# A change to a kernel

A Trainium2 kernel in Tile for eight cores. Each change is traced through the code before it is run; then its result is given, and at the end why.

## The inputs

From the reference program:

~~~python
D_MODEL = 1024
BATCH = 1
SEQ = 1024
DEPTH = 1
N_META = 16
CHUNK = 128
PAD = CHUNK - N_META
HEAD_DIM = 64
SB_HEADS = 4
SB_W = SB_HEADS * HEAD_DIM
SSD_HEADS = 8
SSD_W = SSD_HEADS * HEAD_DIM
SSD_GROUPS = 2
SSD_STATE = 128
SSD_CONV = 4
SSD_CONV_DIM = SSD_W + 2 * SSD_GROUPS * SSD_STATE
HG_HEADS = 4
HG_DK = 64
HG_DV = 64
HG_W = HG_HEADS * HG_DV
D_MIX = SB_W + SSD_W + HG_W
D_FF = 4 * D_MODEL
EPS = 1e-6
TINY = 1e-30
IN_SIZES = (SB_W, SB_W, SB_W,
            SSD_W, SSD_W, SSD_GROUPS * SSD_STATE, SSD_GROUPS * SSD_STATE, SSD_HEADS,
            HG_HEADS * HG_DK, HG_HEADS * HG_DK, HG_W, HG_W)
D_IN = 3 * SB_W + 2 * SSD_W + 2 * SSD_GROUPS * SSD_STATE + SSD_HEADS + 2 * HG_HEADS * HG_DK + 2 * HG_W
kernel_name = 'hymba_sb_ssd_hgrn2_block'
_first_inputs = setup_float32
_narrow_inputs = setup_float32
~~~

The reference program's inputs, by name, type and shape, before any split over the cores:

~~~text
x: bfloat16 [1, 1024, 1024]
meta_tokens: bfloat16 [16, 1024]
hg_lb_logits: bfloat16 [1, 256]
norm_mix_w: bfloat16 [1, 1024]
w_in: bfloat16 [1, 1024, 3336]
sb_q_norm: bfloat16 [1, 64]
sb_k_norm: bfloat16 [1, 64]
sb_out_norm: bfloat16 [1, 4, 64]
ssd_conv_w: bfloat16 [1, 4, 1024]
ssd_conv_b: bfloat16 [1, 1024]
ssd_dt_bias: bfloat16 [1, 8]
ssd_A_log: bfloat16 [1, 8]
ssd_D: bfloat16 [1, 8]
ssd_norm_w: bfloat16 [1, 2, 256]
hg_out_norm: bfloat16 [1, 4, 64]
w_out: bfloat16 [1, 1024, 1024]
norm_mlp_w: bfloat16 [1, 1024]
w_up: bfloat16 [1, 1024, 4096]
w_down: bfloat16 [1, 4096, 1024]
~~~

## The kernel

This version passes the check below. Parts that the changes do not touch are left out, as marked.

~~~python
import ml_dtypes
import numpy as np
import concourse.bass as bass
from concourse import mybir
from concourse.replica_groups import get_cc_xor_peer_info
F32 = mybir.dt.float32
BF = mybir.dt.bfloat16
ACT = mybir.ActivationFunctionType
ALU = mybir.AluOpType
AX = mybir.AxisListType
GROUPS = [list(range(8))]
EPS = 1e-6
NEG = -1e30
NT = 147
OWN = 19
LOG_TINY = 69.07755278982137
NUP = 4
HG_LEVELS = [64, 32, 16, 8, 4, 2, 1]
LOG_EXP = "natural_log_exp_and_others"
# ... lines 20 to 57 left out
def _body(tc, ins, outs):
    nc = tc.nc
    out = outs[0]
    V, A, G, T, SY = nc.vector, nc.scalar, nc.gpsimd, nc.tensor, nc.sync
    with tc.sbuf_pool(name="sb", bufs=1) as sb, tc.psum_pool(name="ps", bufs=1) as pp:
# ... lines 63 to 66 left out
        S = maker(sb)
        pe = tc.sbuf_pool(name="early", bufs=1)
        SE = maker(pe.__enter__())
        def P(shape, dt=F32):
            return pp.tile(shape, dt, name="bank", tag="bank", bufs=5)
        def X(shape, dt=F32):
            return pp.tile(shape, dt, name="aux", tag="aux", bufs=3)
# ... lines 74 to 91 left out
        hgbuf = S([128, 3072], F32, "hgbuf")
# ... lines 93 to 97 left out
        A.dma_start(out=ht[:], in_=head_d[:, :])
        ident, blk, mean_ = ht[:, 0:128], ht[:, 128:256], ht[:, 256:384]
        A.preload_act_table_set(LOG_EXP)
        nw = SE([16, 128], BF, "nw")
        G.dma_start(out=nw[0:8, :], in_=ins["norm_mix_w"][0].rearrange("(t p) -> t p", p=128))
        G.dma_start(out=nw[8:16, :], in_=ins["norm_mlp_w"][0].rearrange("(t p) -> t p", p=128))
        x2 = SE([19, 1024], BF, "x2")
        G.dma_start(out=x2[0:16, :], in_=ins["meta_tokens"][:, :])
        small = SE([34, 128], BF, "small")
        G.dma_start(out=small[32:33, :].rearrange("o (a b) -> o a b", a=2), in_=ins["sb_q_norm"][:, :].unsqueeze(1).to_broadcast([1, 2, 64]))
        G.dma_start(out=small[33:34, :].rearrange("o (a b) -> o a b", a=2), in_=ins["sb_k_norm"][:, :].unsqueeze(1).to_broadcast([1, 2, 64]))
        G.dma_start(out=small[0:32, :], in_=ins["ssd_conv_w"][0].rearrange("j (t p) -> (j t) p", p=128))
        cb8 = SE([128, 128], BF, "cb8")
        V.memset(cb8[:], 0.0)
        G.dma_start(out=cb8[0:8, :], in_=ins["ssd_conv_b"][0].rearrange("(t p) -> t p", p=128))
        b8 = S([128, 24], BF, "b8")
        G.dma_start(out=b8[:, 0:8], in_=ins["ssd_dt_bias"][0:1, :].to_broadcast([128, 8]))
        G.dma_start(out=b8[:, 8:16], in_=ins["ssd_A_log"][0:1, :].to_broadcast([128, 8]))
        G.dma_start(out=b8[:, 16:24], in_=ins["ssd_D"][0:1, :].to_broadcast([128, 8]))
# ... lines 117 to 125 left out
        cc = S([128, 32], F32, "cc")
        def load_w(t, c0, n, ks):
            for k in ks:
                SY.dma_start(out=t[:, k, :], in_=w_in[0, k * 128 : (k + 1) * 128, c0 : c0 + n])
        tf = S([128, f32cat.shape[1]], F32, "tf")
        tab = S([128, cat.shape[1]], BF, "tab")
# ... lines 132 to 136 left out
        SY.dma_start(out=cc[:], in_=core_d[bass.ds(pid, 1), :].to_broadcast([128, 32]))
        triu, onesf = tf[:, 0:128], tf[:, 128:256]
        reset10 = tf[:, 256:336]
# ... lines 140 to 142 left out
        for k, v in parts.items():
            pos[k] = tab[:, o : o + v.shape[1]]
            o += v.shape[1]
# ... lines 146 to 149 left out
        nssd = S([128, 512], BF, "nssd")
        nhg = S([128, 256], BF, "nhg")
        wo = S([128, 8, 1024], BF, "wo")
        def load_up(tile, g):
            for k in range(0, 8, 2):
                SY.dma_start(out=tile[:, k : k + 2, :], in_=ins["w_up"][0, k * 128 : (k + 2) * 128, g * 512 : (g + 1) * 512].rearrange("(k p) n -> p k n", p=128))
        wup = {}
        for g in range(NUP):
            wup[g] = S([128, 8, 512], BF, "wup%d" % g)
        def load_later():
            for k in range(0, 8, 2):
# ... lines 161 to 167 stand in the diff
            A.activation(dst, src, ACT.Ln, bias=eps[0 : src.shape[0], :], scale=scale)
            A.activation(dst, dst, ACT.Exp, scale=-0.5)
        diag = SE([128, 8, 4, 128], BF, "diag")
        zt = diag[:, 0].rearrange("p a b -> p (a b)")
        V.memset(zt, 0.0)
        def warm(n):
            pz_ = P([128, 512])
            for _ in range(n):
                T.matmul(pz_[:], lhsT=zt[:, 0:128], rhs=zt, start=True, stop=True)
        warm(8)
        dtr = S([128, 16], F32, "dtr")
# ... lines 179 to 193 stand in the diff
        V.tensor_copy(out=nwc[:], in_=pt[:])
        pxo = [X([128, 4, 128], BF) for _ in range(2)]
        for k in range(8):
            T.transpose(pxo[k // 4][:, k % 4, :], xo[:, k * 128 : (k + 1) * 128], ident)
        pxm = X([128, 8, 19])
        for k in range(8):
            T.matmul(pxm[:, k, :], lhsT=x2[:, k * 128 : (k + 1) * 128], rhs=sel[:], start=True, stop=True, skip_group_check=True)
        warm(2)
        orow = S([128, 1024], BF, "orow")
        msr = S([128, 2], F32, "msr")
        V.memset(msr[:], 1.0)
        V.scalar_tensor_tensor(out=orow[:], in0=xo[:], scalar=1.0, in1=xo[:], op0=ALU.mult, op1=ALU.mult, accum_out=msr[:, 0:1])
# ... lines 206 to 208 left out
        V.tensor_tensor(out=ym[:], in0=pxm[:], in1=nwc[:, 0:8].unsqueeze(2).to_broadcast([128, 8, 19]), op=ALU.mult)
        V.scalar_tensor_tensor(out=orow[0:19, :], in0=x2[:], scalar=1.0, in1=x2[:], op0=ALU.mult, op1=ALU.mult, accum_out=msr[0:19, 1:2])
        A.activation(xh[:, 0, OWN:NT], pxo[0][:, 0, :], ACT.Copy, scale=nwc[:, 0:1])
        A.activation(xh[:, 1, OWN:NT], pxo[0][:, 1, :], ACT.Copy, scale=nwc[:, 1:2])
        A.activation(xh[:, :, 0:OWN], ym[:], ACT.Copy)
        for k in range(2, 8):
            A.activation(xh[:, k, OWN:NT], pxo[k // 4][:, k % 4, :], ACT.Copy, scale=nwc[:, k : k + 1])
        mrh = S([128, 2], BF, "mrh")
        mrl = S([128, 2], BF, "mrl")
        rsqrt(msr[:], msr[:], 1.0 / 1024)
        for k in range(8):
            V.scalar_tensor_tensor(out=xl[:, k, OWN:NT], in0=pxo[k // 4][:, k % 4, :], scalar=nwc[:, k : k + 1], in1=xh[:, k, OWN:NT], op0=ALU.mult, op1=ALU.subtract)
            if k == 0:
                V.tensor_tensor(out=xl[:, :, 0:OWN], in0=ym[:], in1=xh[:, :, 0:OWN], op=ALU.subtract)
            if k == 3:
                V.tensor_copy(out=mrh[:], in_=msr[:])
                V.tensor_tensor(out=mrl[:], in0=msr[:], in1=mrh[:], op=ALU.subtract)
# ... lines 226 to 234 left out
        def proj_pass(ps, c0, lo_col, src, ts=(0, 1)):
            for t in ts:
                for k in range(8):
                    w = wqkv[:, k, c0 + t * 128 : c0 + (t + 1) * 128]
                    T.matmul(ps[:, t, :], lhsT=w, rhs=src[:, k, lo_col:NT], start=(k == 0 and t == 0 and src is xh), stop=(k == 7 and src is xl), skip_group_check=True)
        def scale_rows(ps, lo_col, name):
            n = NT - lo_col
            nrm = SE([128, 2, n], F32, "n" + name)
            V.tensor_tensor(out=nrm[:], in0=ps[:], in1=rbc[:, lo_col:NT].unsqueeze(1).to_broadcast([128, 2, n]), op=ALU.mult)
# ... lines 244 to 260 left out
        pt = P([128, 34], BF)
        T.transpose(pt[:], small[:], ident[0:34, 0:34])
        cols = S([128, 34], F32, "cols")
        V.tensor_copy(out=cols[:], in_=pt[:])
# ... lines 265 to 275 left out
        V.tensor_tensor(out=xn[:, :, 0:OWN], in0=ym[:], in1=rbc[:, 0:OWN].unsqueeze(1).to_broadcast([128, 8, OWN]), op=ALU.mult)
        rk = head_rsqrt(sqk, NT)
        proj_pass(pqr, 0, OWN, xl)
        V.scalar_tensor_tensor(out=nk[:], in0=nk[:], scalar=cols[:, 33:34], in1=rk, op0=ALU.mult, op1=ALU.mult)
        V.tensor_copy(out=mk[:, :, 0, :], in_=nk[:, :, OWN:NT])
        V.tensor_tensor(out=mk[:, :, 1, :], in0=nk[:, :, OWN:NT], in1=mk[:, :, 0, :], op=ALU.subtract)
        def row_proj(ps, w, c0, n, own=True):
# ... lines 283 to 289 left out
        every = S([128, 8, 768], BF, "every")
        with tc.collective(replica_groups=GROUPS, shared_outs=[every[:]], sems=2) as co:
            co.remote_dma_broadcast_einops(every[:, :, 0:512], mine[:, 0:512], remote_sem=co.sems[0], repeat="R p f -> S p R f")
# ... lines 293 to 297 left out
            co.remote_dma_broadcast_einops(every[:, :, 512:768], mine[:, 512:768], remote_sem=co.sems[1], repeat="R p f -> S p R f")
# ... lines 299 to 302 left out
            co.wait_inc(co.sems[0], 16, acquire=[every[:, :, 0:512]])
            co.wait_inc(co.sems[1], 16, acquire=[every[:, :, 512:768]])
# ... lines 305 to 307 left out
        V.tensor_scalar(out=qwc[:], in0=cols[:, 32:33], scalar1=0.125, scalar2=None, op0=ALU.mult)
        V.tensor_copy(out=km[:, :, 0, :], in_=nk[:, :, 0:16])
        V.tensor_tensor(out=km[:, :, 1, :], in0=nk[:, :, 0:16], in1=km[:, :, 0, :], op=ALU.subtract)
        rq = head_rsqrt(sqq, 128)
        V.scalar_tensor_tensor(out=nq[:], in0=nq[:], scalar=qwc[:], in1=rq, op0=ALU.mult, op1=ALU.mult)
        V.tensor_copy(out=qh[:], in_=nq[:])
        V.tensor_tensor(out=ql[:], in0=nq[:], in1=qh[:], op=ALU.subtract)
# ... lines 315 to 321 left out
        V.tensor_scalar(out=cb8[:], in0=cb8[:], scalar1=0.5, scalar2=None, op0=ALU.mult)
# ... lines 323 to 329 left out
        def d_step(k):
            st, sp_ = k == 0, k == 7
# ... lines 332 to 342 left out
        def z_pair(slots, out_aps, biases, n, diag_mask=False):
# ... lines 344 to 348 left out
            for si, kap in enumerate(slots):
                for hp in range(2):
                    for khl, qt in ((0, qh), (1, qh), (0, ql)):
                        for par, z in ((0, za), (1, zb)):
                            r0, r1 = par * 64, par * 64 + 64
                            first = khl == 0 and qt is qh and not diag_mask
                            T.matmul(z[:, si, hp, :], lhsT=kap[r0:r1, hp, khl, :], rhs=qt[r0:r1, hp, :], start=first, stop=(qt is ql), skip_group_check=diag_mask)
            for si in range(len(slots)):
                for par, z in ((0, za), (1, zb)):
                    kw = {} if biases[si] is None else dict(bias=biases[si])
                    A.activation(out_aps[si][:, par * 256 : par * 256 + 256].rearrange("p (a b) -> p a b", a=2), z[:, si], ACT.Softplus, **kw)
        ek = every[:, :, 0:512].rearrange("p r (a b c) -> p r a b c", a=2, b=2)
        def z_slots(s0, s1):
            z_pair([ek[:, s] for s in range(s0, s1)], [sp[:, s, :] for s in range(s0, s1)], [cc[:, 2 + s : 3 + s] for s in range(s0, s1)], 128)
# ... lines 363 to 367 left out
        V.tensor_tensor(out=dtr[:, 0:8], in0=pdt[:, 0:8], in1=b8[:, 0:8], op=ALU.add)
        V.tensor_tensor(out=dtr[0:16, 8:16], in0=pdm[0:16, :], in1=b8[0:16, 0:8], op=ALU.add)
# ... lines 370 to 372 left out
        A.activation(nl[:], pf[:], ACT.Softplus, scale=-1.0)
        graw = SE([128, 256], F32, "graw")
        V.tensor_copy(out=graw[:], in_=pg)
        vim = S([16, 256], BF, "vim")
        A.activation(vim[:], pim[0:16, :], ACT.Copy)
        dt, dtm = dt2[:, 0:8], dt2[0:16, 8:16]
        pa = S([128, 8], F32, "pa")
        V.tensor_tensor(out=pa[:], in0=dt, in1=aneg[:], op=ALU.mult)
        pam = S([16, 8], F32, "pam")
        V.tensor_tensor(out=pam[:], in0=dtm, in1=aneg[0:16, :], op=ALU.mult)
        nah = S([128, 8], BF, "nah")
        V.tensor_scalar(out=nah[:], in0=pa[:], scalar1=-1.0, scalar2=None, op0=ALU.mult)
        nal = S([128, 8], BF, "nal")
        V.scalar_tensor_tensor(out=nal[:], in0=pa[:], scalar=-1.0, in1=nah[:], op0=ALU.mult, op1=ALU.subtract)
        vi = S([128, 256], BF, "vi")
        V.tensor_copy(out=vi[:], in_=pi)
        qraw = SE([128, 2, 128], F32, "qraw")
        V.tensor_copy(out=qraw[:], in_=pq[:])
        spf = S([128, 2, NT], F32, "spf")
        V.tensor_tensor(out=spf[:], in0=pf[:], in1=nl[:], op=ALU.add)
        kg = S([128, 2, NT], BF, "kg")
        G.tensor_scalar(out=nsb[:], in0=nsb[:], scalar1=-1.0, scalar2=None, op0=ALU.mult)
        G.tensor_scalar(out=nssd[:], in0=nssd[:], scalar1=0.5, scalar2=None, op0=ALU.mult)
        G.tensor_scalar(out=nhg[:], in0=nhg[:], scalar1=0.25, scalar2=None, op0=ALU.mult)
        make_diag(G, (3,))
        qg = S([128, 2, 2, 128], BF, "qg")
        G.memset(qg[:], 0.0)
        dec = [S([128, 4, 128], F32, "dec%d" % g) for g in range(2)]
        def decay_matrix(g):
            sgm = X([128, 4, 128])
            T.matmul(sgm[:], lhsT=ident, rhs=neg.unsqueeze(1).to_broadcast([128, 4, 128]), start=True, stop=False, skip_group_check=True)
            for j in range(4):
                h = g * 4 + j
# ... lines 406 to 419 stand in the diff
        T.matmul(pc[0:16, 24:32], lhsT=onesf[0:16, 0:16], rhs=pam[:], start=True, stop=True)
        cn = S([128, 2, 128], F32, "cn")
        V.tensor_scalar(out=nl[:], in0=nl[:], scalar1=LOG_TINY, scalar2=None, op0=ALU.min)
        for t in range(2):
            V.tensor_tensor_scan(out=cn[:, t, :], data0=onesf, data1=nl[:, t, OWN:NT], initial=0.0, op0=ALU.mult, op1=ALU.add)
        cm = S([128, 2, 16], F32, "cm")
        for t in range(2):
            V.tensor_tensor_scan(out=cm[:, t, :], data0=onesf[:, 0:16], data1=nl[:, t, 0:16], initial=0.0, op0=ALU.mult, op1=ALU.add)
        acs = S([128, 16], F32, "acs")
        V.tensor_copy(out=acs[:], in_=pc[:, 0:16])
        acm = S([16, 16], F32, "acm")
        V.tensor_copy(out=acm[:], in_=pc[0:16, 16:32])
        wend = S([128, 8], F32, "wend")
        V.tensor_tensor(out=wend[:], in0=acs[:, 0:8], in1=acs[:, 8:16], op=ALU.subtract)
        wendm = S([16, 8], F32, "wendm")
        V.tensor_tensor(out=wendm[:], in0=acm[:, 0:8], in1=acm[:, 8:16], op=ALU.subtract)
# ... lines 436 to 443 stand in the diff
        for n, b in enumerate(HG_LEVELS):
            cv = cnf.rearrange("p (m c) -> p m c", c=2 * b)
            dv = dl[:, n, :].rearrange("p (m c) -> p m c", c=2 * b)
            nb = 256 // (2 * b)
            mid = cv[:, :, b - 1 : b].to_broadcast([128, nb, b])
# ... lines 449 to 454 stand in the diff
        ee = SE([128, 2, 144], BF, "ee")
        A.activation(ee[:], de[:], ACT.Exp, scale=-1.0)
# ... lines 457 to 462 stand in the diff
        sg = S([128, 256], F32, "sg")
        A.activation(sg[:], graw[:], ACT.Tanh, scale=0.5)
        ea = S([128, 8], F32, "ea")
        A.activation(ea[:], acs[:, 0:8], ACT.Exp, scale=-1.0)
        ggs, ws = {}, {}
        order = [7, 6, 5, 4, 3, 2, 1, 0, 8]
        abf = abuf[:].bitcast(F32)
        def gexp(n):
            s = order[n]
            np_ = 16 if s == 8 else 128
            ggs[n] = abf[0:np_, (n % 4) * 512 : (n % 4 + 1) * 512]
            A.activation(ggs[n], spm[0:16, :] if s == 8 else sp[:, s, :], ACT.Exp, scale=-1.0)
        sz = S([128, 512], F32, "sz")
        groups = ((0, 3), (3, 6), (6, 8))
        pu = [P([128, t1 - t0, NT]) for t0, t1 in groups]
        for k in range(8):
# ... lines 479 to 486 stand in the diff
        G.tensor_scalar(out=sg[:], in0=sg[:], scalar1=1.0, scalar2=None, op0=ALU.add)
        G.tensor_tensor(out=sg[:], in0=sg[:], in1=graw[:], op=ALU.mult)
        G.tensor_tensor(out=sg[:], in0=sg[:], in1=nhg[:], op=ALU.mult)
        ke = SE([128, 2, 144], BF, "ke")
        V.tensor_tensor(out=ke[:, :, 0:128], in0=ee[:, :, 0:128], in1=kg[:, :, OWN:NT], op=ALU.mult)
        V.tensor_tensor(out=ke[:, :, 128:144], in0=ee[:, :, 128:144], in1=kg[:, :, 0:16], op=ALU.mult)
        xbc = S([128, 8, NT], BF, "xbc")
        def conv_mm(t0, t1):
            ps = P([128, t1 - t0, NT])
            for t in range(t0, t1):
                T.matmul(ps[:, t - t0, :], lhsT=cb8[:], rhs=ident[:, t : t + 1].to_broadcast([128, NT]), start=True, stop=False)
                for j in range(4):
                    T.matmul(ps[:, t - t0, :], lhsT=diag[:, t, j, :], rhs=u[:, t, j : j + NT], start=False, stop=(j == 3))
# ... lines 500 to 505 stand in the diff
        kq = abuf[:, 6144:7936].rearrange("p (a b) -> p a b", a=7)
        ko = abuf[:, 7936:8192]
        V.tensor_copy(out=ko.rearrange("p (a b) -> p a b", a=2), in_=kg[:, :, OWN:NT])
        qo = qs[:].rearrange("p a b -> p (a b)")
        def kq_level(n):
            b = HG_LEVELS[n]
            ev = el[:, n, :].rearrange("p (m c) -> p m c", c=2 * b)
            ov = kq[:, n, :].rearrange("p (m c) -> p m c", c=2 * b)
            kv = ko.rearrange("p (m c) -> p m c", c=2 * b)
            qv = qo.rearrange("p (m c) -> p m c", c=2 * b)
            V.tensor_tensor(out=ov[:, :, 0:b], in0=ev[:, :, 0:b], in1=kv[:, :, 0:b], op=ALU.mult)
            V.tensor_tensor(out=ov[:, :, b : 2 * b], in0=ev[:, :, b : 2 * b], in1=qv[:, :, b : 2 * b], op=ALU.mult)
        for par in range(2):
            r0, r1 = par * 64, par * 64 + 64
            G.tensor_tensor(out=qg[r0:r1, :, par, :], in0=el[r0:r1, 7, :].rearrange("p (a b) -> p a b", a=2), in1=qs[r0:r1], op=ALU.mult)
# ... lines 521 to 558 stand in the diff
            T.matmul(phs[r0 : r0 + 64, h // 2, :], lhsT=ker[:, h * 64 : (h + 1) * 64], rhs=vi[:, h * 64 : (h + 1) * 64], start=True, stop=True)
# ... lines 560 to 594 stand in the diff
        cb = graw[:].rearrange("p (a b) -> p a b", a=2)
        V.tensor_tensor(out=wendm[:], in0=wendm[:], in1=dtm, op=ALU.mult)
# ... lines 597 to 608 stand in the diff
            np_ = 16 if s == 8 else 128
            for par in range(2):
                c0 = par * 256
                src = spm[:, c0 : c0 + 256] if s == 8 else sp[:, s, c0 : c0 + 256]
                if n > 0:
                    T.matmul(suf[par][:], lhsT=upto, rhs=sp[:, order[n - 1], c0 : c0 + 256], start=False, stop=False, skip_group_check=True)
                T.matmul(suf[par][:], lhsT=later, rhs=src, start=(n == 0), stop=True, skip_group_check=True)
                j = (2 * n + par) % 4
                E_, w_ = eb[0:np_, 0, j, :], eb[0:np_, 1, j, :]
                A.activation(E_, suf[par][0:np_, :], ACT.Exp, scale=-1.0)
                ws[n, par] = w_
                V.scalar_tensor_tensor(out=w_, in0=ggs[n][:, c0 : c0 + 256], scalar=-1.0, in1=E_, op0=ALU.add, op1=ALU.mult)
        def attend(n):
            s = order[n]
            vsrc = vm[:] if s == 8 else (mine[:, 512:768] if s == 7 else ev_[:, s, :])
            for par in range(2):
                for hp in range(2):
                    h = hp * 2 + par
                    T.matmul(osb[:, h, :], lhsT=ws[n, par][:, hp * 128 : (hp + 1) * 128], rhs=vsrc[:, h * 64 : (h + 1) * 64], start=(n == 0 and h == 0), stop=(n == 8 and h == 3), skip_group_check=True)
        sc = hgbuf[:, 1024:1280].bitcast(BF).rearrange("p (a b) -> p a b", a=4)
        sd = hgbuf[:, 1920:2048].rearrange("p (a b) -> p a b", a=4)
        def hg_levels(par):
            r0, r1 = par * 64, par * 64 + 64
            pd = P([128, 2, 6, 32])
            for hp in range(2):
                for n in range(6):
                    for m in range(4):
                        c0 = hp * 128 + m * 32
                        lt = kq[r0:r1, n + 2, c0 : c0 + 32] if n < 5 else ko[r0:r1, c0 : c0 + 32]
                        rt = kq[r0:r1, n + 2, c0 : c0 + 32] if n < 5 else qo[r0:r1, c0 : c0 + 32]
                        T.matmul(pd[m * 32 : m * 32 + 32, hp, n, :], lhsT=lt, rhs=rt, start=True, stop=True, skip_group_check=True, tile_position=(r0, m * 32))
            po = P([128, 2, 128])
            for hp in range(2):
                c0 = hp * 128
                T.matmul(po[0:64, hp, 64:128], lhsT=kq[r0:r1, 0, c0 : c0 + 64], rhs=kq[r0:r1, 0, c0 + 64 : c0 + 128], start=True, stop=True, skip_group_check=True, tile_position=(r0, 0))
                for m in range(2):
                    c1 = c0 + m * 64
                    T.matmul(po[m * 64 : m * 64 + 32, hp, m * 64 + 32 : m * 64 + 64], lhsT=kq[r0:r1, 1, c1 : c1 + 32], rhs=kq[r0:r1, 1, c1 + 32 : c1 + 64], start=True, stop=True, skip_group_check=True, tile_position=(r0, m * 64))
            md = hgbuf[:, 1536:1920].rearrange("p (h n t) -> p h n t", h=2, n=6)
            for hp in range(2):
                V.tensor_tensor(out=md[:, hp], in0=pd[:, hp], in1=hgm, op=ALU.mult)
            A.activation(sc[0:64, par::2, 64:128], po[0:64, :, 64:128], ACT.Copy)
# ... lines 651 to 710 stand in the diff
        for g in range(NUP, 8):
            wup[g] = SW([128, 8, 512], BF, "wup%d" % g)
        pm = tc.sbuf_pool(name="mix", bufs=1, reuse_waits="tile")
        es_m = pm.__enter__()
# ... lines 715 to 755 stand in the diff
            V.tensor_tensor(out=yt[:, c], in0=yt[:, c], in1=ydz[:, c], op=ALU.add)
# ... lines 757 to 792 stand in the diff
            V.scalar_tensor_tensor(out=orow[:, h * 64 : (h + 1) * 64], in0=osb[:, h, :], scalar=hss[:, 4 + h : 5 + h], in1=nsb[:, h * 64 : (h + 1) * 64], op0=ALU.mult, op1=ALU.mult)
        pm.__exit__(None, None, None)
        pl = tc.sbuf_pool(name="late", bufs=1, reuse_waits="tile")
        es_l = pl.__enter__()
        SL = maker(es_l)
# ... lines 798 to 801 left out
        ss = SL([128, 1], F32, "ss2")
        uT = sp[:].rearrange("p a (b c) -> p (a b) c", c=128)
        rls = [hgbuf[:, 2048 + j * 512 : 2560 + j * 512] for j in range(2)]
        wdn = [abuf[:, j * 4096 : (j + 1) * 4096].rearrange("p (k n) -> p k n", k=8) for j in range(2)]
        wdn += [SL([128, 8, 512], BF, "wdn%d" % j) for j in range(2)]
        def load_down(tile, f0, c0):
            for f in range(0, 8, 2):
                SY.dma_start(out=tile[:, f : f + 2, :], in_=ins["w_down"][0, (f0 + f) * 128 : (f0 + f + 2) * 128, c0 : c0 + 512].rearrange("(k p) n -> p k n", p=128))
        for j in range(4):
            load_down(wdn[j], j * 8, 0)
        ph = [X([128, 4, 128]) for _ in range(2)]
        for d in range(8):
            T.matmul(ph[d // 4][:, d % 4, :], lhsT=xo[:, d * 128 : (d + 1) * 128], rhs=ident, start=(d % 4 == 0), stop=False, skip_group_check=True)
        def w_out(k0, k1, last):
            for d in range(8):
                for k in range(k0, k1):
                    T.matmul(ph[d // 4][:, d % 4, :], lhsT=wo[:, k, d * 128 : (d + 1) * 128], rhs=oT[:, k, :], start=False, stop=(last and k == k1 - 1), skip_group_check=True)
                if last and d % 4 == 3:
                    for e in range(d - 3, d + 1):
                        if d == 7:
                            A.activation(hT[:, e, :], ph[e // 4][:, e % 4, :], ACT.Copy, scale=nwc[:, 8 + e : 9 + e])
# ... lines 823 to 829 left out
        def h_split():
            for c in range(2):
                A.activation(hhi[:, c * 4 : c * 4 + 4, :], ph[c][:], ACT.Copy)
                V.tensor_tensor(out=hlo[:, c * 4 : c * 4 + 4, :], in0=ph[c][:], in1=hhi[:, c * 4 : c * 4 + 4, :], op=ALU.subtract)
        def h_rows():
            for c in range(2):
                ps = P([128, 512])
                for d in range(4):
                    for src in (hhi, hlo):
# ... lines 839 to 846 stand in the diff
            T.matmul(ps, lhsT=uT[:, f, :], rhs=w[:, f % 8, o0 : o0 + n], start=(f == 0), stop=(f == 31))
        for g in range(8):
            ps = P([128, 4, 128])
            for f, k in [(f, k) for f in range(4) for k in range(8)] if g else [(f, k) for k in range(8) for f in range(4)]:
                T.matmul(ps[:, f, :], lhsT=wup[g][:, k, f * 128 : (f + 1) * 128], rhs=hT[:, k, :], start=(k == 0 and (g > 0 or f == 0)), stop=(k == 7), skip_group_check=(g == 0))
            rl = rls[g % 2]
            A.activation(rl, ps[:].rearrange("p a b -> p (a b)"), ACT.Relu)
            V.tensor_tensor(out=uT[:, g * 4 : g * 4 + 4, :].rearrange("p a b -> p (a b)"), in0=rl, in1=rl, op=ALU.mult)
            if g < 4:
                load_down(wup[g], g * 8, 512)
            if g == 0:
                h_split()
            if g == 2:
# ... lines 860 to 867 stand in the diff
                for f in range(32):
                    down(ps[:], f, c0, n)
                V.scalar_tensor_tensor(out=land[:, 0, :], in0=ps[:], scalar=ss[:], in1=h_[:, c0 : c0 + n], op0=ALU.mult, op1=ALU.add)
                for arm in tc.SwitchCoreId([mybir.EngineType.Pool], n=128):
# ... lines 872 to 874 left out
                    if r:
                        co.remote_dma(land[:, r, :], land[:, 0, :], remote_sem=sem, pid=to.peer_pid, routing_id=to.peer_routing_id, dma_engine_mask=to.peer_dma_mask)
                    else:
                        if c0 == 0:
                            co.wait_entry_barrier(synchronizes=[every[:, 1:2, 0:1]])
                        inc = sum(get_cc_xor_peer_info(base + o, o).peer_dma_mask.bit_count() for o in range(1, 8))
                        co.wait_inc(sem, inc, acquire=[land[:, 1:8, :]])
                SY.dma_start(out=out[0].rearrange("(r p) f -> p r f", p=128)[:, :, c0 : c0 + n], in_=land)
        pl.__exit__(None, None, None)
        pw.__exit__(None, None, None)
~~~

## The check

Each version is built for the chip and then run in the instruction-level simulator with its race detector on. The run must end, and the outputs must be finite and agree with the reference within bounds. A version can fail by a data race, a semaphore race, a deadlock, NaN or inf, wrong values, a read of memory that it has not written, or a refusal by the build. The simulator fills memory that was never written with NaN and refuses most reads of bytes that still belong to an earlier tile. Tile gives a tile its slot at its first write; tiles of one tag take their slots in the order in which the code first writes them, while other ready work may be reordered; a deadlock over slots is found when the kernel is built.

## Change 1, to the kernel above

~~~diff
--- before.py
+++ after.py
@@ -161,7 +161,8 @@
                 SY.dma_start(out=wz[:, k : k + 2, :], in_=w_in[0, k * 128 : (k + 2) * 128, 768:1280].rearrange("(k p) n -> p k n", p=128))
             for k in range(8):
                 SY.dma_start(out=wo[:, k, :], in_=ins["w_out"][0, k * 128 : (k + 1) * 128, :])
-            load_up(wup[0], 0)
+            for g in range(NUP):
+                load_up(wup[g], g)
         eps = S([128, 1], F32, "eps")
         V.memset(eps[:], EPS)
         def rsqrt(dst, src, scale):
@@ -179,15 +180,27 @@
         V.memset(dtr[:], 0.0)
         u = SE([128, 8, 150], BF, "u")
         G.memset(u[:, :, 0:3], 0.0)
-        mine2f = S([128, 336], F32, "mine2")
+        mine2f = S([128, 8, 42], F32, "mine2")
         mine2 = mine2f[:].bitcast(BF)
+        every2f = S([128, 9, 42], F32, "every2")
+        every2 = every2f[:].bitcast(BF)
+        mine3f = S([128, 8, 42], F32, "mine3")
+        mine3 = mine3f[:].bitcast(BF)
+        every3f = S([128, 8, 42], F32, "every3")
+        every3 = every3f[:].bitcast(BF)
+        land2 = S([128, 8, 256], BF, "land2")
+        first = S([128, 8], F32, "first")
+        mhalf = S([128, 4], F32, "mhalf")
+        G.memset(mhalf[:], -0.5)
+        G.memset(first[:], 0.0)
+        G.memset(first[:, 0:1], 1.0)
+        G.memset(every2f[:, 0, :], 0.0)
         spm = S([128, 512], BF, "spm")
         G.memset(spm[:], 0.0)
         rowsm = SE([128, 768], BF, "rowsm")
         G.memset(rowsm[:], 0.0)
         xwm = SE([128, 512], BF, "xwm")
         G.memset(xwm[:], 0.0)
-        G.memset(mine2f[:, 256:272], 0.0)
         pt = P([128, 16], BF)
         T.transpose(pt[:], nw[:], ident[0:16, 0:16])
         nwc = S([128, 16], F32, "nwc")
@@ -406,14 +419,13 @@
                 for n_ in (nah, nal):
                     T.matmul(sgm[:, j, :], lhsT=n_[:, h : h + 1].to_broadcast([128, 128]), rhs=upto, start=False, stop=(n_ is nal and j == 3), skip_group_check=True)
             return sgm
-        def decay_exp(g, sgm, j):
-            A.activation(dec[g][:, j, :], sgm[:, j, :], ACT.Exp, bias=acs[:, g * 4 + j : g * 4 + j + 1])
+        def decay_exp(g):
+            A.activation(dec[g][:], dec[g][:], ACT.Exp)
         pc = X([128, 32])
         z_slots(0, 2)
         sg0 = decay_matrix(0)
         z_slots(2, 4)
         sg1 = decay_matrix(1)
-        tot_out = mine2f[:, 256:266]
         T.matmul(pc[:, 0:8], lhsT=triu, rhs=pa[:], start=True, stop=True)
         T.matmul(pc[:, 8:16], lhsT=onesf, rhs=pa[:], start=True, stop=True)
         T.matmul(pc[0:16, 16:24], lhsT=triu[0:16, 0:16], rhs=pam[:], start=True, stop=True)
@@ -436,8 +448,9 @@
         de = SE([128, 2, 144], F32, "de")
         V.tensor_tensor(out=de[:, :, 0:128], in0=cn[:, :, 127:128].to_broadcast([128, 2, 128]), in1=cn[:], op=ALU.subtract)
         V.tensor_tensor(out=de[:, :, 128:144], in0=cm[:, :, 15:16].to_broadcast([128, 2, 16]), in1=cm[:], op=ALU.subtract)
-        G.tensor_copy(out=tot_out[:, 0:8], in_=acs[:, 8:16])
-        G.tensor_copy(out=tot_out[:, 8:10], in_=cn[:, :, 127])
+        G.memset(land2[:], 0.0)
+        G.tensor_copy(out=mine2f[:, :, 40], in_=acs[:, 8:16])
+        G.tensor_copy(out=mine2f[:, :, 41].rearrange("p (a q) -> p a q", a=2), in_=cn[:, :, 127:128].to_broadcast([128, 2, 4]))
         dl = hgbuf[:, 0:2048].rearrange("p (a b) -> p a b", a=8)
         el = hgbuf[:, 2048:3072].bitcast(BF).rearrange("p (a b) -> p a b", a=8)
         cnf = cn[:].rearrange("p a b -> p (a b)")
@@ -449,6 +462,8 @@
             V.tensor_tensor(out=dv[:, :, 0:b], in0=mid, in1=cv[:, :, 0:b], op=ALU.subtract)
             V.tensor_tensor(out=dv[:, :, b : 2 * b], in0=cv[:, :, b : 2 * b], in1=mid, op=ALU.subtract)
         V.tensor_copy(out=dl[:, 7, :], in_=cnf)
+        for g, sgm in enumerate((sg0, sg1)):
+            V.tensor_tensor(out=dec[g][:], in0=sgm[:], in1=acs[:, g * 4 : g * 4 + 4].unsqueeze(2).to_broadcast([128, 4, 128]), op=ALU.add)
         z_slots(4, 6)
         z_slots(6, 7)
         A.preload_act_table_set(EXP_TANH)
@@ -457,6 +472,7 @@
         A.activation(kg[:], spf[:], ACT.Exp, scale=-1.0)
         A.activation(wend[:], wend[:], ACT.Exp)
         A.activation(wendm[:], wendm[:], ACT.Exp)
+        A.activation(mine2f[:, :, 40:42], mine2f[:, :, 40:42], ACT.Exp, scale=-1.0)
         tq = SE([128, 2, 128], BF, "tq")[:]
         A.activation(tq, qraw[:], ACT.Tanh, scale=0.5)
         A.activation(el, dl, ACT.Exp, scale=-1.0)
@@ -479,8 +495,7 @@
             for (t0, t1), ps in zip(groups, pu):
                 for t in range(t0, t1):
                     T.matmul(ps[:, t - t0, :], lhsT=wx[:, k, t * 128 : (t + 1) * 128], rhs=xn[:, k, :], start=(k == 0 and t == t0), stop=(k == 7), skip_group_check=True)
-        for j in range(4):
-            decay_exp(0, sg0, j)
+        decay_exp(0)
         for (t0, t1), ps in zip(groups, pu):
             V.tensor_copy(out=u[:, t0:t1, 3:150], in_=ps[:])
         G.memset(hgbuf[:, 1024:1280], 0.0)
@@ -500,6 +515,7 @@
             return ps
         def conv_act(ps, t0, t1):
             A.activation(th[:, t0:t1, :], ps[:], ACT.Tanh)
+        def conv_out(ps, t0, t1):
             V.scalar_tensor_tensor(out=xbc[:, t0:t1, :], in0=th[:, t0:t1, :], scalar=1.0, in1=ps[:], op0=ALU.add, op1=ALU.mult)
         qs = S([128, 2, 128], BF, "qs")
         V.scalar_tensor_tensor(out=qs[:], in0=tq, scalar=1.0, in1=qraw[:], op0=ALU.add, op1=ALU.mult)
@@ -521,38 +537,34 @@
         kq_level(6)
         pc0 = conv_mm(0, 3)
         conv_act(pc0, 0, 3)
+        pc1 = conv_mm(3, 6)
+        conv_out(pc0, 0, 3)
+        conv_act(pc1, 3, 6)
         kq_level(5)
-        decay_exp(1, sg1, 0)
-        pc1 = conv_mm(3, 6)
-        conv_act(pc1, 3, 6)
-        decay_exp(1, sg1, 1)
         pc2 = conv_mm(6, 8)
+        conv_out(pc1, 3, 6)
+        conv_act(pc2, 6, 8)
         ptr = P([128, 6, 128], BF)
         pke = P([128, 4, 128], BF)
+        for t in range(3):
+            T.transpose(ptr[:, t, :], xbc[:, t, OWN:NT], ident)
         for t in range(2):
             T.transpose(pke[:, t, :], ke[:, t, 0:128], ident)
         for t in range(2):
             T.transpose(pke[0:16, 2 + t, :], ke[:, t, 128:144], ident)
+        for t in range(3, 6):
+            T.transpose(ptr[:, t, :], xbc[:, t, OWN:NT], ident)
         pz = P([128, 512])
         def z_step(k):
             T.matmul(pz[:], lhsT=xn[:, k, OWN:NT], rhs=wz[:, k, :], start=(k == 0), stop=(k == 7))
-        z_step(0)
-        z_step(1)
-        for t in range(3):
-            T.transpose(ptr[:, t, :], xbc[:, t, OWN:NT], ident)
-        conv_act(pc2, 6, 8)
-        kq_level(4)
-        kq_level(3)
-        decay_exp(1, sg1, 2)
-        decay_exp(1, sg1, 3)
         ker = SE([128, 256], BF, "ker")
         A.activation(ker[:], pke[:, 0:2, :].rearrange("p a b -> p (a b)"), ACT.Copy)
         kerm = SE([16, 256], BF, "kerm")
         A.activation(kerm[:], pke[0:16, 2:4, :].rearrange("p a b -> p (a b)"), ACT.Copy)
-        z_step(2)
-        z_step(3)
-        for t in range(3, 6):
-            T.transpose(ptr[:, t, :], xbc[:, t, OWN:NT], ident)
+        z_step(0)
+        rows = S([128, 768], BF, "rows")
+        V.tensor_copy(out=rows[:], in_=ptr[:].rearrange("p a b -> p (a b)"))
+        z_step(1)
         phs = P([128, 4, 64])
         for h in range(4):
             r0 = (h % 2) * 64
@@ -560,35 +572,37 @@
         for h in range(4):
             r0 = (h % 2) * 64
             T.matmul(phs[r0 : r0 + 64, 2 + h // 2, :], lhsT=kerm[:, h * 64 : (h + 1) * 64], rhs=vim[:, h * 64 : (h + 1) * 64], start=True, stop=True)
-        rows = S([128, 768], BF, "rows")
-        V.tensor_copy(out=rows[:], in_=ptr[:].rearrange("p a b -> p (a b)"))
-        A.activation(mine2[:, 544:672].rearrange("p (a b) -> p a b", a=2), phs[:, 0:2, :], ACT.Copy)
+        A.activation(mine2[:, :, 64:80], phs[:, 0:2, :].rearrange("p a (q f) -> p (a q) f", f=16), ACT.Copy)
         hsm = S([128, 2, 64], F32, "hsm")
         A.activation(hsm[:], phs[:, 2:4, :], ACT.Copy)
         def hb(ap, n):
             return ap.unsqueeze(2).to_broadcast([n, 8, 64])
         def h3(ap):
             return ap.rearrange("p (h d) -> p h d", h=8)
-        for k in range(4, 8):
-            z_step(k)
         wdt = S([128, 8], F32, "wdt")
         V.tensor_tensor(out=wdt[:], in0=wend[:], in1=dt, op=ALU.mult)
         xwd = SE([128, 512], BF, "xwd")
         V.tensor_tensor(out=h3(xwd[:]), in0=h3(rows[:, 0:512]), in1=hb(wdt[:], 128), op=ALU.mult)
-        pst = P([128, 512])
+        z_step(2)
+        z_step(3)
+        pst = X([128, 512])
         for g in range(2):
             T.matmul(pst[:, g * 256 : (g + 1) * 256], lhsT=rows[:, 512 + g * 128 : 640 + g * 128], rhs=xwd[:, g * 256 : (g + 1) * 256], start=True, stop=True)
+        conv_out(pc2, 6, 8)
+        V.tensor_copy(out=mine2[:, :, 0:64], in_=pst[:].rearrange("p (h d) -> p h d", h=8))
+        kq_level(4)
+        kq_level(3)
+        for k in range(4, 8):
+            z_step(k)
         gexp(0)
+        decay_exp(1)
         A.activation(sz[:], pz[:], ACT.Tanh, scale=0.5)
-        A.preload_act_table_set(LOG_EXP)
-        V.tensor_copy(out=mine2[:, 0:512], in_=pst[:])
         ptm = P([128, 6, 128], BF)
         for t in range(6):
             T.transpose(ptm[:, t, :], xbc[:, t, 0:128], ident)
         xdt = S([128, 512], BF, "xdt")
         G.tensor_tensor(out=h3(xdt[:]), in0=h3(rows[:, 0:512]), in1=hb(dt, 128), op=ALU.mult)
         xD = S([128, 512], BF, "xD")
-        G.tensor_tensor(out=h3(xD[:]), in0=h3(rows[:, 0:512]), in1=hb(b8[:, 16:24], 128), op=ALU.mult)
         pcb = P([128, 2, 128])
         for g in range(2):
             T.matmul(pcb[:, g, :], lhsT=xbc[:, 4 + g, OWN:NT], rhs=xbc[:, 6 + g, OWN:NT], start=True, stop=True)
@@ -597,12 +611,9 @@
         for n in range(3):
             kq_level(n)
         V.scalar_tensor_tensor(out=sz[:], in0=sz[:], scalar=1.0, in1=pz[:], op0=ALU.add, op1=ALU.mult)
-        V.tensor_copy(out=wup[1][0:1, 0, 0:1], in_=mine2[0:1, 0:1])
-        for g in range(1, NUP):
-            load_up(wup[g], g)
-        osb = X([128, 4, 64])
         ev_ = every[:, :, 512:768]
         suf = [X([128, 256]) for _ in range(2)]
+        osb = X([128, 4, 64])
         eb = abuf[:, 4096:6144].rearrange("p (a b c) -> p a b c", a=2, b=4)
         def suffix(n):
             s = order[n]
@@ -651,60 +662,64 @@
             for m in range(2):
                 A.activation(sc[m * 64 : m * 64 + 32, par::2, m * 64 + 32 : m * 64 + 64], po[m * 64 : m * 64 + 32, :, m * 64 + 32 : m * 64 + 64], ACT.Copy)
             V.tensor_reduce(out=sd[:, par::2, :], in_=md.rearrange("p h n t -> p h t n"), op=ALU.add, axis=AX.X)
-        every2f = S([128, 8, 336], F32, "every2")
-        every2 = every2f[:].bitcast(BF)
-        with tc.collective(replica_groups=GROUPS, shared_outs=[every2f[:]], sems=1) as co:
-            (recv,) = co.sems
-            co.remote_dma_broadcast_einops(every2f[:], mine2f[:], remote_sem=recv, repeat="R p f -> S p R f")
+        Mt = hgbuf[:, 2048:2560].bitcast(BF).rearrange("p (a b) -> p a b", a=8)
+        ydz = hgbuf[:, 0:512]
+        sze = hgbuf[:, 512:1024]
+        yt = hgbuf[:, 1024:1536]
+        stm = S([128, 512], BF, "stm")
+        def decay_cb(g):
+            G.tensor_tensor(out=Mt[:, g * 4 : g * 4 + 4, :], in0=cb[:, g : g + 1, :].to_broadcast([128, 4, 128]), in1=dec[g][:], op=ALU.mult)
+        def prefix():
+            for run, c0, c1, w in ((run64, 0, 64, 40), (run16, 64, 80, 41)):
+                for c in range(8):
+                    st = every2[:, c, c0:c1]
+                    if c < 2:
+                        V.tensor_copy(out=run[:, c, :], in_=st)
+                    else:
+                        V.scalar_tensor_tensor(out=run[:, c, :], in0=run[:, c - 1, :], scalar=every2f[:, c, w : w + 1], in1=st, op0=ALU.mult, op1=ALU.add)
+                V.tensor_copy(out=mine3[:, :, c0:c1], in_=run)
+            for w in (40, 41):
+                V.tensor_tensor_scan(out=mine3f[:, :, w], data0=every2f[:, 0:8, w], data1=first[:], initial=0.0, op0=ALU.mult, op1=ALU.add)
+        def meta_state():
+            psm = P([128, 512])
+            for g in range(2):
+                T.matmul(psm[:, g * 256 : (g + 1) * 256], lhsT=rowsm[:, 512 + g * 128 : 640 + g * 128], rhs=xwm[:, g * 256 : (g + 1) * 256], start=True, stop=True)
+            A.activation(stm[:], psm[:], ACT.Copy)
+        run64 = hgbuf[:, 2560:3072].rearrange("p (a b) -> p a b", a=8)
+        run16 = hgbuf[:, 1280:1408].rearrange("p (a b) -> p a b", a=8)
+        stmw = S([128, 512], BF, "stmw")
+        hsmw = S([128, 2, 64], BF, "hsmw")
+        with tc.collective(replica_groups=GROUPS, shared_outs=[every2f[:], every3f[:]], sems=2) as co:
+            co.remote_dma_broadcast_einops(every2f[:, 1:9, :], mine2f[:], remote_sem=co.sems[0], rearrange="R p S f -> S p R f")
             suffix(0)
             A.activation(cb, pcb[:], ACT.Copy)
             gexp(1)
-            Mt = hgbuf[:, 2048:2560].bitcast(BF).rearrange("p (a b) -> p a b", a=8)
-            for g in range(2):
-                G.tensor_tensor(out=Mt[:, g * 4 : g * 4 + 4, :], in0=cb[:, g : g + 1, :].to_broadcast([128, 4, 128]), in1=dec[g][:], op=ALU.mult)
-            ydz = hgbuf[:, 0:512]
-            sze = hgbuf[:, 512:1024]
-            yt = hgbuf[:, 1024:1536]
+            decay_cb(0)
+            hg_levels(0)
+            A.activation(rowsm[0:16, :], ptm[0:16].rearrange("p a b -> p (a b)"), ACT.Copy)
+            gexp(2)
+            suffix(1)
+            attend(0)
+            co.wait_inc(co.sems[0], 16, acquire=[every2f[:, 1:9, :]])
+            prefix()
+            decay_cb(1)
+            co.remote_dma_broadcast_einops(every3f[:], mine3f[:], remote_sem=co.sems[1], rearrange="R p S f -> S p R f")
+            hg_levels(1)
+            gexp(3)
+            suffix(2)
+            G.tensor_tensor(out=h3(xwm[0:16, :]), in0=h3(rowsm[0:16, 0:512]), in1=hb(wendm[:], 16), op=ALU.mult)
+            attend(1)
+            gexp(4)
+            suffix(3)
+            G.tensor_tensor(out=h3(xD[:]), in0=h3(rows[:, 0:512]), in1=hb(b8[:, 16:24], 128), op=ALU.mult)
+            for m in range(4):
+                G.tensor_copy(out=sc[m * 32 : m * 32 + 32, :, m * 32 : m * 32 + 32], in_=sd[m * 32 : m * 32 + 32])
+            attend(2)
+            meta_state()
+            gexp(5)
+            suffix(4)
             G.tensor_tensor(out=h3(sze), in0=h3(sz[:]), in1=hb(ea[:], 128), op=ALU.mult)
-            co.wait_inc(recv, 16, acquire=[every2f[:]])
-        hg_levels(0)
-        gexp(2)
-        suffix(1)
-        attend(0)
-        hg_levels(1)
-        gexp(3)
-        suffix(2)
-        A.activation(rowsm[0:16, :], ptm[0:16].rearrange("p a b -> p (a b)"), ACT.Copy)
-        G.tensor_tensor(out=h3(xwm[0:16, :]), in0=h3(rowsm[0:16, 0:512]), in1=hb(wendm[:], 16), op=ALU.mult)
-        attend(1)
-        gexp(4)
-        tm = hgbuf[:, 1280:1360].rearrange("p (a b) -> p a b", a=10)
-        V.tensor_tensor(out=tm, in0=every2f[:, :, 256:266].rearrange("p i h -> p h i"), in1=cc[:, 10:18].unsqueeze(1).to_broadcast([128, 10, 8]), op=ALU.mult)
-        pre = hgbuf[:, 1360:1440].rearrange("p (a b) -> p a b", a=10)
-        V.tensor_tensor_scan(out=pre.rearrange("p a b -> p (a b)"), data0=reset10, data1=tm.rearrange("p a b -> p (a b)"), initial=0.0, op0=ALU.mult, op1=ALU.add)
-        lw = hgbuf[:, 1440:1520].rearrange("p (a b) -> p a b", a=10)
-        V.tensor_tensor(out=lw, in0=pre, in1=pre[:, :, 7:8].to_broadcast([128, 10, 8]), op=ALU.subtract)
-        V.tensor_tensor(out=lw, in0=lw, in1=cc[:, 2:10].unsqueeze(1).to_broadcast([128, 10, 8]), op=ALU.add)
-        W_ = hgbuf[:, 2944:3024].rearrange("p (a b) -> p a b", a=10)
-        wm = hgbuf[:, 3024:3034]
-        def weigh(eng, s):
-            src, wt = (stm[:], wm[:, 0:8].unsqueeze(2)) if s == 7 else (every2[:, s, 0:512], W_[:, 0:8, s : s + 1])
-            eng.tensor_tensor(out=h3(sw[:, s, :]), in0=h3(src), in1=wt.to_broadcast([128, 8, 64]), op=ALU.mult)
-        psm = P([128, 512])
-        stm = S([128, 512], BF, "stm")
-        def meta_state():
-            for g in range(2):
-                T.matmul(psm[:, g * 256 : (g + 1) * 256], lhsT=rowsm[:, 512 + g * 128 : 640 + g * 128], rhs=xwm[:, g * 256 : (g + 1) * 256], start=True, stop=True)
-            A.activation(stm[:], psm[:], ACT.Copy)
-        suffix(3)
-        A.activation(W_, lw, ACT.Exp)
-        A.activation(wm, pre[:, :, 7], ACT.Exp, scale=-1.0)
-        for m in range(4):
-            G.tensor_copy(out=sc[m * 32 : m * 32 + 32, :, m * 32 : m * 32 + 32], in_=sd[m * 32 : m * 32 + 32])
-        gexp(5)
-        attend(2)
-        suffix(4)
-        meta_state()
+            co.wait_inc(co.sems[1], 16, acquire=[every3f[:]])
         pe.__exit__(None, None, None)
         pw = tc.sbuf_pool(name="wup", bufs=1, reuse_waits="tile")
         SW = maker(pw.__enter__())
@@ -715,41 +730,33 @@
         SM = maker(es_m)
         for g in range(NUP, 8):
             load_up(wup[g], g)
-        sw = SM([128, 8, 512], BF, "sw")
-        shw = SM([128, 8, 2, 64], BF, "shw")
-        for s in range(3, 7):
-            weigh(G, s)
-        G.tensor_tensor(out=shw[:, 7], in0=hsm[:], in1=wm[:, 8:10].unsqueeze(2).to_broadcast([128, 2, 64]), op=ALU.mult)
-        G.tensor_tensor(out=shw[:, 0:7], in0=every2[:, 0:7, 544:672].rearrange("p s (a b) -> p s a b", a=2), in1=W_[:, 8:10, 0:7].rearrange("p h s -> p s h").unsqueeze(3).to_broadcast([128, 7, 2, 64]), op=ALU.mult)
-        gexp(6)
-        weigh(V, 0)
-        attend(3)
-        suffix(5)
-        gexp(7)
-        weigh(V, 1)
-        attend(4)
+        G.tensor_tensor(out=h3(stmw[:]), in0=h3(stm[:]), in1=hb(every3f[:, :, 40], 128), op=ALU.mult)
+        G.tensor_tensor(out=hsmw[:], in0=hsm[:], in1=every3f[:, 0::4, 41:42].to_broadcast([128, 2, 64]), op=ALU.mult)
         pyd = P([128, 512])
         T.matmul(pyd[:], lhsT=ident, rhs=xD[:], start=True, stop=False, skip_group_check=True)
         for h in range(8):
             T.matmul(pyd[:, h * 64 : (h + 1) * 64], lhsT=Mt[:, h, :], rhs=xdt[:, h * 64 : (h + 1) * 64], start=False, stop=(h == 7), skip_group_check=True)
+        attend(3)
+        gexp(6)
+        suffix(5)
         V.tensor_tensor(out=ydz, in0=pyd[:], in1=sz[:], op=ALU.mult)
         ohg = P([128, 4, 64])
         for h in range(4):
             T.matmul(ohg[:, h, :], lhsT=sc[:, h, :], rhs=vi[:, h * 64 : (h + 1) * 64], start=(h == 0), stop=False, skip_group_check=True)
+        attend(4)
+        gexp(7)
         suffix(6)
-        gexp(8)
-        weigh(V, 2)
-        weigh(V, 7)
-        attend(5)
         sss = SM([128, 2], F32, "sss")
+        hss = SM([128, 8], F32, "hss")
+        hsq = SM([128, 8, 64], F32, "hsq")
         pyo = [None, None]
+        def rsqrt_small(ap):
+            G.tensor_scalar(out=ap, in0=ap, scalar1=EPS, scalar2=None, op0=ALU.add)
+            G.tensor_tensor(out=ap, in0=ap, in1=mhalf[:, 0 : ap.shape[1]], op=ALU.pow)
         def cross_mm(g):
             pyo[g] = P([128, 256])
-            for s in range(8):
-                T.matmul(pyo[g][:], lhsT=xbc[:, 6 + g, OWN:NT], rhs=sw[:, s, g * 256 : (g + 1) * 256], start=(s == 0), stop=(s == 7))
-        def cross_post(g):
-            cross_v(g)
-            cross_a(g)
+            T.matmul(pyo[g][:], lhsT=xbc[:, 6 + g, OWN:NT], rhs=every3[:, 4 * g : 4 * g + 4, 0:64], start=True, stop=False)
+            T.matmul(pyo[g][:], lhsT=xbc[:, 6 + g, OWN:NT], rhs=stmw[:, g * 256 : (g + 1) * 256], start=False, stop=True)
         def cross_v(g):
             c = slice(g * 256, (g + 1) * 256)
             V.tensor_tensor(out=yt[:, c], in0=pyo[g][:], in1=sze[:, c], op=ALU.mult)
@@ -757,36 +764,40 @@
         def cross_a(g):
             c = slice(g * 256, (g + 1) * 256)
             ysq = SM([128, 256], BF, "ysq%d" % g)
-            A.activation(ysq[:], yt[:, c], ACT.Square, accum_out=sss[:, g : g + 1])
-        suffix(7)
-        cross_mm(0)
-        attend(6)
-        cross_mm(1)
-        cross_post(0)
-        cross_v(1)
-        suffix(8)
-        cross_a(1)
-        for h in range(4):
-            for s in range(8):
-                T.matmul(ohg[:, h, :], lhsT=qg[:, h // 2, h % 2, :], rhs=shw[:, s, h // 2, :], start=False, stop=(h == 3 and s == 7), skip_group_check=True)
-        attend(7)
-        rsqrt(sss[:], sss[:], 0.25 / 256)
-        attend(8)
-        hsq = SM([128, 8, 64], F32, "hsq")
-        A.activation(hsq[:, 0:4, :], ohg[:], ACT.Square, scale=0.5)
-        A.activation(hsq[:, 4:8, :], osb[:], ACT.Square)
-        for g in range(2):
-            V.scalar_tensor_tensor(out=orow[:, 256 + g * 256 : 512 + g * 256], in0=yt[:, g * 256 : (g + 1) * 256], scalar=sss[:, g : g + 1], in1=nssd[:, g * 256 : (g + 1) * 256], op0=ALU.mult, op1=ALU.mult)
+            A.activation(ysq[:], yt[:, c], ACT.Square, scale=1.0 / 32, accum_out=sss[:, g : g + 1])
         oT = hgbuf[:, 1536:2048].bitcast(BF).rearrange("p (a b) -> p a b", a=8)
         def o_transpose(k0, k1):
             pt = P([128, k1 - k0, 128], BF)
             for k in range(k0, k1):
                 T.transpose(pt[:, k - k0, :], orow[:, k * 128 : (k + 1) * 128], ident)
-            A.activation(oT[:, k0:k1, :], pt[:], ACT.Copy)
-        hss = SM([128, 8], F32, "hss")
+            V.tensor_copy(out=oT[:, k0:k1, :], in_=pt[:])
+        for h in range(4):
+            for s in range(2):
+                rhs = hsmw[:, h // 2, :] if s else every3[:, h // 2 * 4 : h // 2 * 4 + 4, 64:80]
+                T.matmul(ohg[:, h, :], lhsT=qg[:, h // 2, h % 2, :], rhs=rhs, start=False, stop=(h == 3 and s == 1), skip_group_check=True)
+        cross_mm(0)
+        cross_mm(1)
+        attend(5)
+        gexp(8)
+        suffix(7)
+        cross_v(0)
+        cross_v(1)
+        cross_a(0)
+        cross_a(1)
+        attend(6)
+        suffix(8)
+        rsqrt_small(sss[:])
+        A.activation(hsq[:, 0:4, :], ohg[:], ACT.Square, scale=1.0 / 16)
+        V.tensor_reduce(out=hss[:, 0:4], in_=hsq[:, 0:4, :], op=ALU.add, axis=AX.X)
+        rsqrt_small(hss[:, 0:4])
+        for g in range(2):
+            V.scalar_tensor_tensor(out=orow[:, 256 + g * 256 : 512 + g * 256], in0=yt[:, g * 256 : (g + 1) * 256], scalar=sss[:, g : g + 1], in1=nssd[:, g * 256 : (g + 1) * 256], op0=ALU.mult, op1=ALU.mult)
+        attend(7)
+        attend(8)
         o_transpose(2, 6)
-        V.tensor_reduce(out=hss[:], in_=hsq[:], op=ALU.add, axis=AX.X)
-        rsqrt(hss[:], hss[:], 1.0 / 64)
+        A.activation(hsq[:, 4:8, :], osb[:], ACT.Square, scale=0.125)
+        V.tensor_reduce(out=hss[:, 4:8], in_=hsq[:, 4:8, :], op=ALU.add, axis=AX.X)
+        rsqrt_small(hss[:, 4:8])
         for h in range(4):
             V.scalar_tensor_tensor(out=orow[:, 768 + h * 64 : 832 + h * 64], in0=ohg[:, h, :], scalar=hss[:, h : h + 1], in1=sg[:, h * 64 : (h + 1) * 64], op0=ALU.mult, op1=ALU.mult)
         for h in range(4):
@@ -839,8 +850,8 @@
                         T.matmul(ps[:, d * 128 : (d + 1) * 128], lhsT=src[:, c * 4 + d, :], rhs=ident, start=(src is hhi and d == 0), stop=(src is hlo), skip_group_check=True)
                 V.tensor_copy(out=h_[:, c * 512 : (c + 1) * 512], in_=ps[:])
             A.activation(hlo[:].rearrange("p a b -> p (a b)"), h_[:], ACT.Square, accum_out=ss[:])
-            A.activation(ss[:], ss[:], ACT.Ln, bias=eps[:], scale=1.0 / 1024)
-            A.activation(ss[:], ss[:], ACT.Exp, scale=-1.0)
+            V.tensor_scalar(out=ss[:], in0=ss[:], scalar1=1.0 / 1024, scalar2=EPS, op0=ALU.mult, op1=ALU.add)
+            V.reciprocal(out=ss[:], in_=ss[:])
         def down(ps, f, c0, n):
             w = wdn[f // 8] if c0 == 0 else wup[f // 8]
             o0 = c0 % 512
@@ -860,8 +871,8 @@
                 h_rows()
         pieces = [(0, 512), (512, 256), (768, 256)]
         def landing(c0, n):
-            return every[:, :, c0 : c0 + n] if c0 < 768 else every2[:, :, c0 - 768 : c0 - 768 + n]
-        with tc.collective(replica_groups=GROUPS, shared_outs=[every[:], every2f[:]], sems=len(pieces)) as co:
+            return every[:, :, c0 : c0 + n] if c0 < 768 else land2[:, :, c0 - 768 : c0 - 768 + n]
+        with tc.collective(replica_groups=GROUPS, shared_outs=[every[:], land2[:]], sems=len(pieces)) as co:
             for (c0, n), sem in zip(pieces, co.sems):
                 land = landing(c0, n)
                 ps = P([128, n])
~~~

### Trace

1. Inventory in diff order.
- Loads: `load_later` issues `load_up` for all four `wup` tiles.
- Tiles: `mine2f` becomes [128,8,42]. `every2f` becomes [128,9,42]; `mine3f`, `every3f`, `land2`, `first` and `mhalf` are new, and memsets are added.
- Decay: `decay_exp(g)` is one Exp on `dec[g]`, after a Vector add of `sgm` and `acs`. Columns 40 and 41 hold totals, then their Exp.
- Convolution: `conv_out` is split from `conv_act`; the transposes and `z_step` calls are reordered. `pst` moves from tag bank to tag aux.
- `preload_act_table_set(LOG_EXP)` and the tiny `wup[1]` copy go. `suf` is declared before `osb`.
- Collective: two sends on two semaphores, with `prefix()` between them.
- Mix: `sw` and `shw` go; `stmw` and `hsmw` come. `rsqrt_small` uses pow on GpSimd.
- Tail: `ss` by reciprocal; the third landing is `land2`.

2. Space. The removed large `every2f` took 8·336·4 = 10752 bytes per partition. The new pool tiles are 1512 + 1344 + 1344 + 4096 + 32 + 16 + 1024 + 256 = 9624 bytes before padding; `mine2f` stays at 1344, and `stm` keeps its size. The padding of a few tiles does not exceed the difference of 1128 bytes by much, if at all. The mix pool loses 8192 + 2048 bytes. No shortage shows.

3. Is `mine2f` fully written before its send, now that the memset of 256:272 is gone? Per slice there are 84 bf16 columns. `mine2[:, :, 0:64]` comes from `pst`, and `mine2[:, :, 64:80]` from `phs`. f32 columns 40 and 41 are bf16 80:84, written by the two GpSimd copies. `phs` columns 0:2 are written for rows 0..63 and 64..127 by h = 0..3. All 84 columns and 128 partitions are covered. The `(a q) f` view merges a stride of 64 with q stride 16, which is regular.

4. Prefix by hand. `every2[:, 0]` is zero and index 1+R holds rank R. c = 0 copies zero; c = 1 copies rank 0's state; c = 2 gives run[1]·decay(rank 1) + state(rank 1), since `every2f[:, 2, w]` is rank 1. c = 7 ends with rank 6. So run[c] is the state entering chunk c. The scan starts with 0·0 + 1 = 1, then 1·decay(rank 0) + 0, and so on: the product of the ranks before c. Both are right for the meta state.

5. Signs. `wend` is acs minus total followed by a positive Exp, and `ea` is Exp of -acs, so `acs` accumulates positive amounts. The total's decay is exp(-total), which `scale=-1.0` on 40:42 gives. The same holds for `cn`, whose `de` is exponentiated with -1.

6. Second exchange. Rank R owns head R of the SSD state and 16 columns of half R//4, and sends slice S to core S. On arrival `every3[:, 4g:4g+4, 0:64]` is the four heads of group g, 256 columns, matching `pyo[g]`. `every3[:, h//2*4 : h//2*4+4, 64:80]` is 4·16 = 64 columns, matching `ohg[:, h, :]`. `every3f[:, 0::4, 41:42]` picks ranks 0 and 4, one per half. `mine3` is fully written: 0:64, 64:80 and both scalar columns.

7. Does a wait meet the wrong increment? The two sends use `co.sems[0]` and `co.sems[1]`, each waited for once at 16. The first acquire covers `every2f[:, 1:9, :]`; slot 0 is local only, and the peers' destination begins at 1. `every3f` has no earlier local write. Neither exchange can fill the other's count.

8. Can the exchange stall? Every core sends `mine2f` before its first wait and `mine3f` after `prefix`. The prefix needs only the first arrival. `xwm`, on GpSimd after the second send, feeds `meta_state`, which neither send needs. No cycle.

9. Aux slots (3). `pc` is released by the `acs`/`acm` copies, `sg0` and `sg1` by the new adds. `pst` is released by the copy into `mine2`. Then `suf[0]`, `suf[1]` are first written in `suffix(0)` and `osb` in `attend(0)`; none needs a later release. `ph` takes the `suf` slots after `suffix(8)`.

10. Bank slots (5). `pu` releases three on the `u` copies. Then `pc0`, `pc1`, `pc2`, `ptr`, `pke` fill five; `pz` waits for `conv_out(pc0)` and `phs` for `conv_out(pc1)`, both of which depend only on their Tanh. `ptm` can use `ptr`'s or `pke`'s place, which end with the `rows`, `ker` and `kerm` copies. Later `pcb`, `pd`, `po`, `psm` come when earlier ones have readers already issued. `pyd`, `ohg`, two `pyo` and the transpose fit in five.

11. `hgbuf` overlaps. `Mt` (2048:2560) and `run64` (2560:3072) cover `el`, whose last readers are `kq_level(0..2)` and `qg`, earlier in code. `run16` (1280:1408) lies past `sc` (1024:1280). `yt` (1024:1536) overwrites both after the `sc` matmuls and `mine3` copies. `oT` follows `md` and `sd`. All are slices of one tracked tile.

12. Attention rings. `ggs` has four slots: `gexp(4)` follows `suffix(0)`, `gexp(7)` follows `suffix(3)`, `gexp(8)` follows `suffix(4)`, and each precedes its own suffix. `eb` holds two n: `suffix(2)` comes after `attend(0)`, `suffix(5)` after `attend(3)`, `suffix(8)` after `attend(6)`. No value is overwritten early.

13. Scales. (1/32)² = 1/1024 = 0.25/256; (1/16)² = 1/256 = 0.25/64; 0.125² = 1/64. EPS is added in `rsqrt_small`, and power -0.5 follows. `ss` was exp(-ln x), now a reciprocal of the same x. The `dec` add equals the former bias.

14. Legality. GpSimd's operands in the changed lines (`acs`, `cn`, `sss`, `hss`, `mhalf`, `cb` among them) are all SBUF; the Trainium skill's PSUM page says GpSimd cannot touch PSUM, and none does. The `dec` add has one PSUM input. Is pow allowed in a GpSimd `tensor_tensor`? The Trainium skill does not say; the printed lines show no refusal. Removing the LOG_EXP preload is harmless to printed code: the Ln in `rsqrt` has no later printed call.

15. `land2`: the early memset precedes the final collective, which lists it in `shared_outs`. The third piece fits 256 columns. The pool exit still follows `meta_state`, the last reader of `rowsm` and `xwm`. `wup` 0..3 are persistent tiles without earlier contents, so early loads disturb nothing.

16. No fault was found. The riskiest new access is the peers' write into `every2f` beside the local zero slot; `acquire=[every2f[:, 1:9, :]]` before `prefix()` closes it. What stays open is the builder's view of pow and of 3-D moving operands against 2-D outputs. The forecast is a pass.

Verdict before the run: it passes the check (chance of passing: 72 in 100).

### Result

The version passed the check.

## Why change 1 passed

A near version read memory that it had not written, or went out of bounds:

~~~text
concourse.bass_interp.WorkerFailure: Worker process crashed during simulation: 7 (exit code 1)
Worker 7 raised RuntimeError: Attempt to read data for sbuf tensor land2_184 (id: 37) accessed memory that's partially uninitialized
~~~

From that version to this one:

~~~diff
--- before.py
+++ after.py
@@ -449,4 +449,5 @@
         V.tensor_tensor(out=de[:, :, 0:128], in0=cn[:, :, 127:128].to_broadcast([128, 2, 128]), in1=cn[:], op=ALU.subtract)
         V.tensor_tensor(out=de[:, :, 128:144], in0=cm[:, :, 15:16].to_broadcast([128, 2, 16]), in1=cm[:], op=ALU.subtract)
+        G.memset(land2[:], 0.0)
         G.tensor_copy(out=mine2f[:, :, 40], in_=acs[:, 8:16])
         G.tensor_copy(out=mine2f[:, :, 41].rearrange("p (a q) -> p a q", a=2), in_=cn[:, :, 127:128].to_broadcast([128, 2, 4]))
~~~

The easiest place to break was the third output piece. Its landing moved from `every2`, which the earlier broadcast had already filled, to the new tile `land2`.

Locally, `V.scalar_tensor_tensor(out=land[:, 0, :], ...)` writes slot 0 only. Slots 1 to 7 are named only as `remote_dma` destinations, within `shared_outs` and in `acquire=[land[:, 1:8, :]]`, yet `SY.dma_start(..., in_=land)` reads all eight. `G.memset(land2[:], 0.0)` gives every byte a local write first.

Without that line, the near version stopped on worker 7 with `land2_184 ... partially uninitialized`. The differing lines are that memset alone. The message names the tensor, not the reader; the output DMA is the likely one.

The deciding rule, that most reads of never-written bytes are refused, the one of `land2` among them, comes from the check and the message. The peers' writes all go to core 0, the one whose `r` is 0; worker 7 is core 6, so nothing landed in its slots 1 to 7. `every3f` has no memset and is filled by a broadcast push on every core, and it was read without complaint; the `remote_dma` pieces land on core 0 alone. In the kernel before the change, `every2f` had been filled whole by its broadcast before it was reused as a landing.

The state exchange also holds: `every2f` slot 0 is zeroed locally, slots 1 to 8 come from the pushes of the eight cores, and each send has its own semaphore.

The trace in hindsight. Steps 3 to 7 close the new exchange and hold on recount (84 bf16 columns per slice, ranks 0 and 4, one count of 16 per semaphore). Step 15 names the `land2` memset but only places it before the collective; it does not say that the memset gives slots 1 to 7 their only local write, which is what the near version lacked. Step 16 ranks `every2f` as the riskiest access, while the near version failed at `land2`. The pass settles the doubts about GpSimd `pow` and the moving-operand shapes for the build and the simulator; the chip is not run.

To carry over. When a change gives a remote landing a fresh tile in place of one already filled, check for each core which local line or arrival writes each slot that the later whole-tile read covers, and do not assume that `remote_dma` arrivals come on every core.
